# A change to a kernel

A Trainium2 kernel in Tile for eight cores. Each change is traced through the code before it is run; then its result is given, and at the end why.

## The inputs

From the reference program:

~~~python
D_MODEL = 1024
BATCH = 1
SEQ = 256
DEPTH = 2
EXPAND = 2
MIX_W = EXPAND * D_MODEL
A_W = MIX_W // 2
B_W = MIX_W - A_W
POOL_WINDOWS = (2, 4, 8, 16)
POOL_GROUPS = len(POOL_WINDOWS)
POOL_CH = A_W // POOL_GROUPS
CONV_K = 31
IN0_W = A_W + 2 * B_W + MIX_W
HEAD_DIM = 64
N_HEADS = D_MODEL // HEAD_DIM
ATT_W = N_HEADS * HEAD_DIM
IN1_W = 4 * ATT_W
MOBA_BLOCK = 256
MOBA_TOPK = 3
Q_CHUNK = 32
N_EVEN = (DEPTH + 1) // 2
N_ODD = DEPTH // 2
EPS = 1e-6
kernel_name = "hybrid_pool_conformer_moba_block"
_drawn_inputs = setup_float32
def setup_float32(seed: int = 0) -> dict:
    key = jax.random.key(0)
    ks = jax.random.split(key, 20)
    f32 = jnp.float32
    nrm = lambda k, shape, scale: jax.random.normal(k, shape, f32) * scale
    return {
        "x": nrm(ks[0], (BATCH, SEQ, D_MODEL), 1.0),
        "norm0_g": 1.0 + nrm(ks[1], (N_EVEN, D_MODEL), 0.05),
        "w_in0": nrm(ks[2], (N_EVEN, D_MODEL, IN0_W), D_MODEL ** -0.5),
        "pool_w": nrm(ks[3], (N_EVEN, POOL_GROUPS, POOL_CH, POOL_CH), POOL_CH ** -0.5),
        "pool_scale": 1.0 + nrm(ks[4], (N_EVEN, A_W), 0.1),
        "conv_w": nrm(ks[5], (N_EVEN, CONV_K, B_W), CONV_K ** -0.5),
        "conv_b": nrm(ks[6], (N_EVEN, B_W), 0.02),
        "cnorm_g": 1.0 + nrm(ks[7], (N_EVEN, B_W), 0.05),
        "cnorm_b": nrm(ks[8], (N_EVEN, B_W), 0.02),
        "w_out0": nrm(ks[9], (N_EVEN, MIX_W, D_MODEL), 0.5 * MIX_W ** -0.5),
        "norm1_g": 1.0 + nrm(ks[10], (N_ODD, D_MODEL), 0.05),
        "w_in1": nrm(ks[11], (N_ODD, D_MODEL, IN1_W), D_MODEL ** -0.5),
        "q_norm_g": 1.0 + nrm(ks[12], (N_ODD, HEAD_DIM), 0.05),
        "k_norm_g": 1.0 + nrm(ks[13], (N_ODD, HEAD_DIM), 0.05),
        "w_out1": nrm(ks[14], (N_ODD, ATT_W, D_MODEL), 0.5 * ATT_W ** -0.5),
    }
def setup_float32(seed=0):
    import zlib
    import numpy as np
    out = dict(_drawn_inputs(seed))
    spreads = {}
    factors = {'norm0_g': 3.293,
     'pool_scale': 3.115,
     'conv_b': 8.0,
     'cnorm_g': 7.703,
     'cnorm_b': 8.0,
     'norm1_g': 6.1,
     'q_norm_g': 8.0,
     'k_norm_g': 8.0}
    for name, (base, spread) in spreads.items():
        noise = np.random.default_rng([zlib.crc32(name.encode()), seed]).standard_normal(out[name].shape)
        drawn = base * np.exp(spread * noise) if base else spread * noise
        out[name] = __import__('jax').numpy.asarray(drawn.astype(out[name].dtype))
    for name, factor in factors.items():
        out[name] = (out[name] * factor).astype(out[name].dtype)
    return out
def setup_inputs():
    return {k: jnp.asarray(v).astype(jnp.bfloat16) for k, v in setup_float32(0).items()}
~~~

## The kernel

This version passes the check below.

~~~python
import numpy as np
import ml_dtypes
from concourse import mybir
import concourse.bass as bass
F16 = mybir.dt.float16
BF = mybir.dt.bfloat16
F32 = mybir.dt.float32
ALU = mybir.AluOpType
ACT = mybir.ActivationFunctionType
AX = mybir.AxisListType
CORES = ("core_a", "core_b", "hbm")
EPS = 1e-6
SC = 16.0
NEG = -1e30
def input_shard_spec():
    return {
        "pool_w": (None, ("core_a", "core_b"), None, "hbm"),
        "pool_scale": (None, CORES),
        "conv_w": (None, None, CORES),
        "conv_b": (None, CORES),
        "cnorm_g": (None, CORES),
        "cnorm_b": (None, CORES),
        "w_out0": (None, None, CORES),
        "norm1_g": (None, CORES),
        "w_out1": (None, None, CORES),
    }
def _constants():
    bf = ml_dtypes.bfloat16
    pool = np.zeros((4, 256, 256), np.float32)
    for g, w in enumerate((2, 4, 8, 16)):
        for t in range(256):
            lo = max(t + 1 - w, 0)
            pool[g, lo:t + 1, t] += 1.0 / (t + 1 - lo)
            pool[g, t, t] -= 1.0
    slopes = np.exp2(-8.0 * np.arange(1, 17, dtype=np.float32) / 16).astype(np.float32)
    ab = slopes[:, None] * np.arange(256, dtype=np.float32)[None, :]
    hi = ab.astype(bf)
    mid = (ab - hi.astype(np.float32)).astype(bf)
    lo_ = (ab - hi.astype(np.float32) - mid.astype(np.float32)).astype(bf)
    row = np.stack([hi, mid, lo_], 0).reshape(3, 8, 512).transpose(1, 0, 2).copy()
    return pool.astype(np.float16), row
def kernel(tc, ins, outs):
    nc = tc.nc
    out = outs[0]
    pool_np, row_np = _constants()
    pm_d = nc.inline_tensor(pool_np, name="cst_pm")
    row_d = nc.inline_tensor(row_np, name="cst_row")
    V, A, P, G, S = nc.vector, nc.scalar, nc.tensor, nc.gpsimd, nc.sync
    with tc.sbuf_pool(name="sb", bufs=1) as sb, tc.psum_pool(name="ps", bufs=7) as pp, \
            tc.psum_pool(name="pw", bufs=1) as pwp:
        def T(shape, dt, name):
            return sb.tile(shape, dt, name=name)
        def PS(shape, dt=F32):
            return pp.tile(shape, dt, name="psum", tag="psum")
        stall = T([128, 8, 4], F32, "stall")
        s1all = T([128, 8, 2], F32, "s1all")
        ya_all = [T([128, 8, 128], F16, f"ya_all{n}") for n in range(2)]
        yb_all = [T([128, 8, 128], F16, f"yb_all{n}") for n in range(2)]
        h1 = [T([128, 8, 128], F16, f"h1_{n}") for n in range(2)]
        y1all = [T([128, 8, 128], F16, f"y1all{n}") for n in range(2)]
        oall = [T([64, 8, 128], BF, f"oall{n}") for n in range(4)]
        bufs = [stall, s1all] + ya_all + yb_all + h1 + y1all + oall
        with tc.collective(replica_groups=[list(range(8))], shared_outs=[b[:] for b in bufs], sems=len(bufs)) as cc, \
                tc.manual_schedule():
            sems = list(cc.sems)
            def gather(dst, src, spread=False):
                r = sems.pop()
                if spread:
                    inc = cc.remote_dma_broadcast_einops(dst[:], src, remote_sem=r, repeat="R (a k) f -> S (R a) k f", sizes={"k": 8})
                else:
                    inc = cc.remote_dma_broadcast_einops(dst[:], src, remote_sem=r, repeat="R p f -> S p R f")
                cc.wait_inc(r, inc, acquire=[dst[:]])
            hs = [slice(0, 128), slice(128, 256)]
            c1 = [slice(0, 1), slice(1, 2)]
            xt = T([128, 2, 1024], BF, "xt")
            xr = ins["x"][0].rearrange("(n p) d -> p n d", p=128)
            S.dma_start(out=xt[:, :, 0:512], in_=xr[:, :, 0:512])
            pid = S.partition_id()
            rows_a = T([8, 128], BF, "rows_a")
            A.dma_start(out=rows_a[:], in_=ins["norm0_g"][0].rearrange("(k p) -> k p", p=128))
            A.dma_start(out=xt[:, :, 512:1024], in_=xr[:, :, 512:1024])
            rows_b = T([31, 128], BF, "rows_b")
            A.dma_start(out=rows_b[:], in_=ins["conv_w"][0])
            A.preload_act_table_set("silu_and_others")
            wrm = T([128, 256], BF, "wrm")
            V.memset(wrm[:], 0.0)
            pdum = pwp.tile([128, 256], F32, name="pdum")
            def warm(n):
                for _ in range(n):
                    P.matmul(pdum[:], lhsT=wrm[:, 0:128], rhs=wrm[:], start=True, stop=True, skip_group_check=True)
            idf = T([128, 128], F32, "idf")
            G.memset(idf[:], 1.0)
            G.affine_select(out=idf[:], in_=idf[:], pattern=[[-1, 128]], compare_op=ALU.is_equal, fill=0.0, base=0, channel_multiplier=1)
            idb = T([128, 128], BF, "idb")
            V.tensor_copy(idb[:], idf[:])
            zi = T([128, 164], F16, "zi")
            V.memset(zi[:], 0.0)
            idh = zi[:, 30:158]
            V.tensor_copy(idh, idf[:])
            id4 = T([128, 32], BF, "id4")
            for q in range(4):
                sl = slice(q * 32, q * 32 + 32)
                V.tensor_copy(id4[sl, :], idf[sl, sl])
            nhalf = T([128, 2], F32, "nhalf")
            V.memset(nhalf[:], -0.5)
            onesf = T([128, 1], F32, "onesf")
            V.memset(onesf[:], 1.0)
            ones3 = T([128, 128], BF, "ones3")
            V.memset(ones3[:], 1.0)
            onesh = T([128, 128], F16, "onesh")
            V.memset(onesh[:], 1.0)
            win = ins["w_in0"][0].rearrange("(k p) (c n) -> p k c n", p=128, c=5)
            wb = T([128, 8, 2, 128], BF, "wb")
            for lo in (0, 4):
                for c in (1, 0):
                    S.dma_start(out=wb[:, lo:lo + 4, c], in_=win[:, lo:lo + 4, 1 + c, bass.ds(pid * 128, 128)])
            wa = T([128, 8, 256], BF, "wa")
            for lo in (0, 4):
                S.dma_start(out=wa[:, lo:lo + 4], in_=win[:, lo:lo + 4, 0, bass.ds((pid // 2) * 256, 256)])
            wz = T([128, 2, 8, 128], BF, "wz")
            pw = T([128, 2, 128], BF, "pw")
            pm = T([128, 2, 256], F16, "pm")
            for j in range(2):
                for lo in (0, 4):
                    S.dma_start(out=wz[:, j, lo:lo + 4], in_=win[:, lo:lo + 4, 3 + j, bass.ds(pid * 128, 128)])
                if j == 0:
                    S.dma_start(out=pw[:], in_=ins["pool_w"][0, 0].rearrange("(p j) e -> p j e", j=2))
                    S.dma_start(out=pm[:], in_=pm_d[bass.ds(pid // 2, 1)].rearrange("o (j p) t -> p (o j) t", p=128))
            wo0 = T([128, 2, 8, 128], BF, "wo0")
            win1 = ins["w_in1"][0].rearrange("(k p) (c n) -> p k c n", p=128, c=4)
            w1 = T([128, 4, 8, 128], BF, "w1")
            wo1 = T([128, 8, 128], BF, "wo1")
            alr = T([128, 512], BF, "alr")
            G.memset(alr[:], 0.0)
            def load_wo0(j):
                S.dma_start(out=wo0[:, j], in_=ins["w_out0"][0, j * 1024:(j + 1) * 1024].rearrange("(p k) d -> p k d", k=8))
            def load_w1(c, lo, n=4, gate=True):
                if gate:
                    V.memset(w1[0:1, c, lo, 0:1], 0.0)
                S.dma_start(out=w1[:, c, lo:lo + n], in_=win1[:, lo:lo + n, c, bass.ds(pid * 128, 128)])
            load_wo0(1)
            S.dma_start(out=alr[0:3, :], in_=row_d[bass.ds(pid, 1)].rearrange("o r k -> r (o k)"))
            load_w1(0, 0, 4, False)
            rows_d = T([1, 128], BF, "rows_d")
            G.dma_start(out=rows_d[:], in_=ins["conv_b"][:, :])
            rows_c = T([6, 128], BF, "rows_c")
            for j, nm_ in enumerate(["cnorm_g", "cnorm_b", "pool_scale", "norm1_g"]):
                G.dma_start(out=rows_c[j:j + 1, :], in_=ins[nm_][:, :])
            for j, nm_ in enumerate(["q_norm_g", "k_norm_g"]):
                G.dma_start(out=rows_c[4 + j:5 + j, :].rearrange("o (h d) -> o h d", h=2), in_=ins[nm_][:, :].unsqueeze(1).to_broadcast([1, 2, 64]))
            warm(11)
            pss = PS([128, 8], BF)
            P.transpose(pss[:], rows_a[:], idb[0:8, 0:8])
            g0 = T([128, 8], F32, "g0")
            V.tensor_scalar(out=g0[:], in0=pss[:], scalar1=1.0 / SC, scalar2=None, op0=ALU.mult)
            ssq = T([128, 2, 2], F32, "ssq")
            junk = T([128, 4, 512], BF, "junk")
            hT = T([128, 8, 256], F16, "hT")
            pst = []
            psw = None
            def evict(k):
                V.tensor_scalar(out=hT[:, k], in0=pst[k // 2][:, k % 2], scalar1=g0[:, k:k + 1], scalar2=None, op0=ALU.mult)
            for d in range(2):
                for k in range(4 * d, 4 * d + 4):
                    if k % 2 == 0:
                        pst.append(PS([128, 2, 256], BF))
                    for n in range(2):
                        P.transpose(pst[k // 2][:, k % 2, hs[n]], xt[:, n, k * 128:(k + 1) * 128], idb[:])
                if d == 0:
                    psw = PS([128, 33])
                    for b in range(4):
                        for q in range(4):
                            P.matmul(psw[32 * q:32 * q + 32, 8 * b:8 * b + 8], lhsT=rows_b[:, 32 * b:32 * b + 32], rhs=idb[0:31, q:q + 29:4], start=True, stop=True, skip_group_check=True)
                for n in range(2):
                    A.activation(junk[:, 2 * d + n], xt[:, n, d * 512:(d + 1) * 512], ACT.Square, scale=1.0 / 256, accum_out=ssq[:, d, n:n + 1])
            P.matmul(psw[:, 32:33], lhsT=rows_d[:], rhs=ones3[0:1, 0:1], start=True, stop=True, skip_group_check=True)
            for k in range(6):
                evict(k)
            ms = T([128, 2], F32, "ms")
            V.scalar_tensor_tensor(out=ms[:], in0=ssq[:, 0], scalar=4 * EPS / (SC * SC), in1=ssq[:, 1], op0=ALU.add, op1=ALU.add)
            evict(6)
            evict(7)
            r0h = T([128, 2], F32, "r0h")
            G.tensor_tensor(out=r0h[:], in0=ms[:], in1=nhalf[:], op=ALU.pow)
            pidg = G.partition_id()
            xc = T([128, 2, 128], BF, "xc")
            G.tensor_copy(xc[:], xt[:, :, bass.ds(pidg * 128, 128)])
            mkq = T([128, 4, 128], BF, "mkq")
            G.memset(mkq[:], 0.0)
            G.affine_select(out=mkq[:, 2:4], in_=mkq[:, 2:4], pattern=[[0, 2], [1, 128]], compare_op=ALU.is_ge, fill=NEG, base=0, channel_multiplier=-1)
            mqk = T([128, 2, 2, 128], BF, "mqk")
            G.memset(mqk[:], 0.0)
            G.affine_select(out=mqk[:, :, 1], in_=mqk[:, :, 1], pattern=[[0, 2], [-1, 128]], compare_op=ALU.is_ge, fill=NEG, base=0, channel_multiplier=1)
            w4 = T([128, 8, 4], BF, "w4")
            cbias = T([128, 1], F32, "cbias")
            V.tensor_copy(w4[:].rearrange("p i b -> p b i"), psw[:, 0:32].rearrange("p (b i) -> p b i", b=4))
            V.tensor_copy(cbias[:], psw[:, 32:33])
            dg = T([128, 32, 32], BF, "dg")
            def diag(lo, hi):
                V.tensor_tensor(out=dg[:, lo:hi], in0=id4[:].unsqueeze(1).to_broadcast([128, hi - lo, 32]), in1=w4[:].rearrange("p i b -> p (i b)")[:, lo:hi].unsqueeze(2).to_broadcast([128, hi - lo, 32]), op=ALU.mult)
            pbb = [PS([128, 2, 128]) for n in range(2)]
            for k in range(4):
                for n in range(2):
                    P.matmul(pbb[n][:], lhsT=hT[:, k, hs[n]], rhs=wb[:, k], start=(k == 0), stop=False, skip_group_check=True)
            for c in (1, 0):
                for k in range(4, 8):
                    for n in range(2):
                        P.matmul(pbb[n][:, c], lhsT=hT[:, k, hs[n]], rhs=wb[:, k, c], start=False, stop=(k == 7), skip_group_check=True)
            pu = [PS([128, 284]) for b in range(4)]
            diag(0, 32)
            th = T([128, 2, 128], F32, "th")
            uT = T([128, 2, 128], F16, "uT")
            zir = T([128, 2, 164], F16, "zir")
            for n in range(2):
                A.activation(th[:, n], pbb[n][:, 1], ACT.Tanh, scale=r0h[:, c1[n]])
                V.tensor_scalar(out=zir[:, n], in0=zi[:], scalar1=r0h[:, c1[n]], scalar2=None, op0=ALU.mult)
            for n in range(2):
                V.scalar_tensor_tensor(out=uT[:, n], in0=th[:, n], scalar=1.0, in1=pbb[n][:, 0], op0=ALU.add, op1=ALU.mult)
            psa = []
            def aproj(j, lo, hi):
                if lo == 0:
                    psa.append(PS([128, 256]))
                for k in range(lo, hi):
                    P.matmul(psa[j][:], lhsT=wa[:, k, j::2], rhs=hT[:, k], start=(k == 0), stop=(k == 7))
            aproj(0, 0, 4)
            psr = PS([128, 256])
            for n in range(2):
                P.matmul(psr[:, hs[n]], lhsT=onesh[:], rhs=zir[:, n, 30:158], start=True, stop=True)
            warm(1)
            u4 = T([128, 4, 284], F16, "u4")
            for b in range(4):
                for n in range(2):
                    for q in range(4):
                        sl = slice(q, 158) if n == 0 else slice(30, 156 + q)
                        lo = 0 if n == 0 else 158 - q
                        P.matmul(pu[b][32 * q:32 * q + 32, lo:lo + sl.stop - sl.start], lhsT=uT[:, n, 32 * b:32 * b + 32], rhs=zir[:, n, sl], start=True, stop=True, skip_group_check=True)
                if b % 2 == 0:
                    V.tensor_copy(u4[:, b], pu[b][:, 0:284])
                else:
                    A.copy(u4[:, b], pu[b][:, 0:284])
            aproj(0, 4, 8)
            a16 = T([128, 2, 256], F16, "a16")
            A.copy(a16[:, 0], psa[0][:])
            rb = T([128, 256], F32, "rb")
            A.activation(rb[:], psr[:], ACT.Copy, scale=2.0)
            pc = [PS([128, 128]) for n in range(2)]
            for n in range(2):
                for i in range(8):
                    for b in range(4):
                        P.matmul(pc[n][32 * b:32 * b + 32, :], lhsT=dg[:, 4 * i + b], rhs=u4[:, b, 4 * i + n * 128:4 * i + n * 128 + 128], start=(i == 0), stop=(i == 7), skip_group_check=True)
            c16 = T([128, 2, 128], F16, "c16")
            csq = T([128, 2, 128], BF, "csq")
            for n in range(2):
                V.tensor_scalar(out=c16[:, n], in0=pc[n][:], scalar1=cbias[:], scalar2=None, op0=ALU.add)
            A.activation(csq[:, 0], c16[:, 0], ACT.Square)
            V.tensor_tensor(out=csq[:, 1], in0=c16[:, 1], in1=c16[:, 1], op=ALU.mult)
            idb16 = T([128, 128], BF, "idb16")
            V.tensor_scalar(out=idb16[:], in0=idf[:], scalar1=1.0 / SC, scalar2=None, op0=ALU.mult)
            z = T([128, 2, 256], F32, "z")
            sz = T([128, 2, 256], F32, "sz")
            tot = T([128, 2, 2], F32, "tot")
            qv = T([128, 3, 2], F32, "qv")
            vv = T([128, 2], F32, "vv")
            mean = T([128, 2], F32, "mean")
            rs = T([128, 2], F32, "rs")
            ln = T([128, 2, 128], F16, "ln")
            yb = T([128, 2, 128], F32, "yb")
            y = T([128, 2, 256], F16, "y")
            b16 = T([128, 2, 128], F16, "b16")
            psz = {}
            def zproj(j, lo, hi):
                if lo == 0:
                    psz[j] = PS([128, 256])
                for k in range(lo, hi):
                    P.matmul(psz[j][:], lhsT=wz[:, j, k], rhs=hT[:, k], start=(k == 0), stop=(k == 7))
            def zact(j, cols=slice(0, 256)):
                V.tensor_tensor(out=z[:, j, cols], in0=psz[j][:, cols], in1=rb[:, cols], op=ALU.mult)
                A.activation(sz[:, j, cols], z[:, j, cols], ACT.Silu)
            st = T([128, 4], F32, "st")
            pst4 = PS([128, 4])
            def stat(n):
                P.matmul(pst4[:, n:n + 1], lhsT=c16[:, n], rhs=onesh[:, 0:1], start=True, stop=True, skip_group_check=True)
            def statq(n):
                P.matmul(pst4[:, 2 + n:3 + n], lhsT=csq[:, n], rhs=ones3[:, 0:1], start=True, stop=True, skip_group_check=True)
            aproj(1, 0, 4)
            stat(0)
            statq(0)
            stat(1)
            aproj(1, 4, 5)
            statq(1)
            V.tensor_copy(st[:], pst4[:])
            gather(stall, st[:])
            V.memset(wo0[0:1, 0, 0, 0:1], 0.0)
            load_wo0(0)
            load_w1(0, 4)
            load_w1(1, 0)
            load_w1(1, 4, 2)
            aproj(1, 5, 8)
            psv = PS([128, 6], BF)
            P.transpose(psv[:], rows_c[:], idb[0:6, 0:6])
            vec = T([128, 6], F32, "vec")
            V.tensor_copy(vec[:], psv[:])
            cng, cnb, psc, g1, qkg = (T([128, 1], F32, nm) for nm in ("cng", "cnb", "psc", "g1", "qkg"))
            V.tensor_scalar(out=cng[:], in0=vec[:, 0:1], scalar1=32.0, scalar2=None, op0=ALU.mult)
            V.tensor_copy(cnb[:], vec[:, 1:2])
            V.tensor_scalar(out=psc[:], in0=vec[:, 2:3], scalar1=2.0 / SC, scalar2=None, op0=ALU.mult)
            V.tensor_copy(g1[:], vec[:, 3:4])
            V.scalar_tensor_tensor(out=qkg[:], in0=vec[:, 4:5], scalar=0.125, in1=vec[:, 5:6], op0=ALU.mult, op1=ALU.mult)
            A.copy(a16[:, 1], psa[1][:])
            zproj(0, 0, 4)
            psb = [PS([128, 128]) for n in range(2)]
            for n in range(2):
                for j in range(2):
                    P.matmul(psb[n][:], lhsT=a16[:, j, hs[n]], rhs=pw[:, j], start=(j == 0), stop=(j == 1))
                A.activation(b16[:, n], psb[n][:], ACT.Copy, scale=r0h[:, c1[n]])
            zproj(0, 4, 8)
            V.tensor_reduce(out=tot[:].rearrange("p a b -> p (a b)"), in_=stall[:].rearrange("p r f -> p f r"), axis=AX.X, op=ALU.add)
            V.scalar_tensor_tensor(out=qv[:, 0], in0=tot[:, 0], scalar=-1.0 / 1024, in1=tot[:, 0], op0=ALU.mult, op1=ALU.mult)
            V.tensor_scalar(out=qv[:, 1], in0=tot[:, 1], scalar1=-1.0, scalar2=None, op0=ALU.mult)
            V.tensor_scalar(out=qv[:, 2], in0=tot[:, 1], scalar1=1024 * EPS, scalar2=None, op0=ALU.add)
            for n in range(2):
                V.tensor_scalar(out=vv[:, c1[n]], in0=qv[:, 0, c1[n]], scalar1=qv[:, 1, c1[n]], scalar2=qv[:, 2, c1[n]], op0=ALU.max, op1=ALU.add)
            G.tensor_tensor(out=rs[:], in0=vv[:], in1=nhalf[:], op=ALU.pow)
            V.tensor_scalar(out=mean[:], in0=tot[:, 0], scalar1=1.0 / 1024, scalar2=None, op0=ALU.mult)
            pcT = PS([128, 2, 128], F16)
            for n in range(2):
                P.transpose(pcT[:, n], c16[:, n], idh)
            zact(0)
            zproj(1, 0, 3)
            psy = PS([128, 256])
            for n in range(2):
                P.matmul(psy[:], lhsT=b16[:, n], rhs=pm[:, n], start=(n == 0), stop=(n == 1))
            zproj(1, 3, 6)
            def yaout(n):
                V.scalar_tensor_tensor(out=y[:, 0, hs[n]], in0=psy[:, hs[n]], scalar=psc[:], in1=sz[:, 0, hs[n]], op0=ALU.mult, op1=ALU.mult)
                gather(ya_all[n], y[:, 0, hs[n]], True)
            def ybout(n):
                V.scalar_tensor_tensor(out=y[:, 1, hs[n]], in0=yb[:, n], scalar=1.0 / SC, in1=sz[:, 1, hs[n]], op0=ALU.mult, op1=ALU.mult)
                gather(yb_all[n], y[:, 1, hs[n]], True)
            def lnorm(n):
                V.tensor_scalar(out=ln[:, n], in0=pcT[:, n], scalar1=mean[:, c1[n]], scalar2=rs[:, c1[n]], op0=ALU.subtract, op1=ALU.mult)
            def lntr(n):
                P.transpose(ptn[:, n], ln[:, n], idh)
            def lnact(n):
                A.activation(yb[:, n], ptn[:, n], ACT.Silu, scale=cng[:], bias=cnb[:])
            t1 = T([128, 2], F32, "t1")
            et1 = T([128, 2], F32, "et1")
            lt = T([128, 2], F32, "lt")
            r1 = T([128, 2], F32, "r1")
            qsq = T([128, 2, 256], F32, "qsq")
            qm = T([128, 2, 4], F32, "qm")
            qr = T([128, 2, 4], F32, "qr")
            qk16 = T([128, 2, 2, 128], F16, "qk16")
            ex = T([128, 2, 128], F32, "ex")
            zr = T([128, 2, 128], F32, "zr")
            sz1 = T([128, 2, 128], F32, "sz1")
            kT = T([128, 256], F16, "kT")
            nm = T([128, 2, 2], BF, "nm")
            rl = T([128, 2, 2], F32, "rl")
            y1 = T([128, 2, 128], F16, "y1")
            y1T = T([128, 2, 128], F16, "y1T")
            o16 = T([128, 2, 128], BF, "o16")
            pT = [T([128, n + 1, 2, 128], F16, f"pT{n}") for n in range(2)]
            ptt = {}
            pq, pz, pv, pt, pS, pe, po, pf = ({} for _ in range(8))
            def qkproj(n):
                pq[n] = PS([128, 2, 128])
                for k in range(8):
                    P.matmul(pq[n][:], lhsT=h1[n][:, k], rhs=w1[:, 0:2, k], start=(k == 0), stop=(k == 7))
            def proj1(n, d, c):
                if d is pz:
                    d[n] = pdum[:, hs[n]]
                else:
                    d[n] = PS([128, 128])[:]
                for k in range(8):
                    P.matmul(d[n], lhsT=h1[n][:, k], rhs=w1[:, c, k], start=(k == 0), stop=(k == 7), skip_group_check=True)
            def n_sq(n):
                A.activation(qsq[:, n], pq[n][:].rearrange("p a b -> p (a b)"), ACT.Square)
            def n_red(n):
                V.tensor_reduce(out=qm[:, n], in_=qsq[:, n].rearrange("p (a d) -> p a d", d=64), axis=AX.X, op=ALU.add)
            def n_ln(n):
                A.activation(qm[:, n], qm[:, n], ACT.Ln, scale=1.0 / 64, bias=et1[:, c1[n]])
            def n_exp(n):
                A.activation(qr[:, n], qm[:, n], ACT.Exp, scale=-0.5)
            def n_mul(n):
                V.tensor_tensor(
                    out=qk16[:, n].rearrange("p c (h d) -> p (c h) d", d=64),
                    in0=pq[n][:].rearrange("p c (h d) -> p (c h) d", d=64),
                    in1=qr[:, n].unsqueeze(2).to_broadcast([128, 4, 64]), op=ALU.mult)
            def qktr_pe(n):
                if n == 0:
                    ptt[1] = PS([128, 2, 128], F16)
                ptt[0, n] = PS([128, 128], F16)
                P.transpose(ptt[1][:, n], qk16[:, n, 1], idh)
                P.transpose(ptt[0, n][:], qk16[:, n, 0], idh)
            def qktr_kev(n):
                A.copy(kT[:, hs[n]], ptt[1][:, n])
            def qktr_qev(n):
                for h in range(2):
                    sl = slice(h * 64, h * 64 + 64)
                    V.tensor_scalar(out=qT[sl, n, h], in0=ptt[0, n][sl, :], scalar1=qkg[sl], scalar2=None, op0=ALU.mult)
            def s_pre(n):
                w = 128 * (n + 1)
                pS[n] = PS([128, 2, w])
                P.matmul(pS[n][:], lhsT=idb[:], rhs=mqk[:, :, 1 - n:2].rearrange("p h a b -> p h (a b)"), start=True, stop=False, skip_group_check=True)
                P.matmul(pS[n][:], lhsT=ones3[:], rhs=alr[:].rearrange("r (h k) -> r h k", h=2)[:, :, 0:w], start=False, stop=False, skip_group_check=True)
            def s_mm(n):
                for h in range(2):
                    P.matmul(pS[n][:, h], lhsT=qT[:, n, h], rhs=kT[:, 0:128 * (n + 1)], start=False, stop=(h == 1), skip_group_check=True)
            def s_max(n):
                V.tensor_reduce(out=nm[:, n], in_=pS[n][:], axis=AX.X, op=ALU.max, negate=True)
            def e_pre(n):
                pe[n] = PS([128, n + 1, 2, 128])
                P.matmul(pe[n][:].rearrange("p j h q -> p (j h) q"), lhsT=idb[:], rhs=mkq[:, 2 - 2 * n:4], start=True, stop=False, skip_group_check=True)
                for j in range(n + 1):
                    for h in range(2):
                        P.matmul(pe[n][:, j, h], lhsT=alr[:, h * 256 + j * 128:h * 256 + (j + 1) * 128], rhs=ones3[:], start=False, stop=False, skip_group_check=True)
            def e_mm(n):
                for j in range(n + 1):
                    P.matmul(pe[n][:, j], lhsT=kT[:, hs[j]], rhs=qT[:, n], start=False, stop=False, skip_group_check=True)
            def e_max_pe(n):
                for j in range(n + 1):
                    for h in range(2):
                        P.matmul(pe[n][:, j, h], lhsT=nm[:, n, h:h + 1].to_broadcast([128, 128]), rhs=idb[:], start=False, stop=True, skip_group_check=True)
            def e_exp(n):
                A.activation(pT[n][:], pe[n][:], ACT.Exp)
            def vcopy(n):
                V.tensor_scalar(out=v16[:, n, :, 0:64], in0=pv[n].rearrange("p (h d) -> p h d", d=64), scalar1=r1[:, c1[n]], scalar2=None, op0=ALU.mult)
            def zrelu(n):
                A.activation(zr[:, n], pz[n], ACT.Relu, scale=r1[:, c1[n]], bias=c40[:, 0:1])
            def zsig1():
                A.activation(ex[:], zr[:], ACT.Exp, scale=-1.0, bias=c40[:, 0:1])
                G.tensor_scalar(out=zr[:], in0=zr[:], scalar1=-40.0, scalar2=None, op0=ALU.add)
            def zsig2():
                A.activation(ex[:], ex[:], ACT.Ln, bias=1.0)
            def zsig3():
                A.activation(ex[:], ex[:], ACT.Exp, scale=-1.0, bias=c40[:, 1:2])
            def zmul(n):
                G.tensor_tensor(out=sz1[:, n], in0=zr[:, n], in1=ex[:, n], op=ALU.mult)
            def pvmm(n):
                po[n] = PS([128, 2, 65])
                for h in range(2):
                    for j in range(n + 1):
                        P.matmul(po[n][:, h], lhsT=pT[n][:, j, h], rhs=v16[:, j, h], start=(j == 0), stop=(j == n))
            def y1out(n):
                V.reciprocal(rl[:, n].unsqueeze(2), po[n][:, :, 64:65])
                for h in range(2):
                    V.scalar_tensor_tensor(out=y1[:, n, h * 64:(h + 1) * 64], in0=po[n][:, h, 0:64], scalar=rl[:, n, h:h + 1], in1=sz1[:, n, h * 64:(h + 1) * 64], op0=ALU.mult, op1=ALU.mult)
            def y1send(n):
                py = PS([128, 128], F16)
                P.transpose(py[:], y1[:, n], idh)
                if n == 0:
                    A.copy(y1T[:, n], py[:])
                else:
                    V.tensor_copy(y1T[:, n], py[:])
                gather(y1all[n], y1T[:, n], True)
            def out_pre(n):
                pf[n] = PS([128, 128])
                P.matmul(pf[n][:], lhsT=x1[:, hs[n]], rhs=idf[:], start=True, stop=False)
            def outproj(n):
                for k in range(8):
                    P.matmul(pf[n][:], lhsT=y1all[n][:, k], rhs=wo1[:, k], start=False, stop=(k == 7))
                V.tensor_scalar(out=o16[:, n], in0=pf[n][:], scalar1=SC, scalar2=None, op0=ALU.mult)
                for a in range(2):
                    gather(oall[2 * n + a], o16[a * 64:a * 64 + 64, n])
                for a in range(2):
                    q = 2 * n + a
                    (S, A)[a].dma_start(out=out[0, q * 64:q * 64 + 64, :], in_=oall[q][:].rearrange("p r c -> p (r c)"))
            x1 = T([128, 256], F32, "x1")
            x1sq = T([128, 256], BF, "x1sq")
            h1c = T([128, 256], F16, "h1c")
            s1 = T([128, 2], F32, "s1")
            ptn = PS([128, 2, 128], F16)
            lnorm(0)
            lntr(0)
            zproj(1, 6, 8)
            lnact(0)
            yaout(0)
            s_pre(1)
            e_pre(1)
            ps1 = [PS([128, 128])]
            P.matmul(ps1[0][:], lhsT=xc[:, 0], rhs=idb16[:], start=True, stop=False, skip_group_check=True)
            zact(1, hs[0])
            lnorm(1)
            lntr(1)
            ybout(0)
            lnact(1)
            zact(1, hs[1])
            yaout(1)
            ybout(1)
            load_w1(1, 6, 2)
            ps1.append(PS([128, 128]))
            P.matmul(ps1[1][:], lhsT=xc[:, 1], rhs=idb16[:], start=True, stop=False, skip_group_check=True)
            A.preload_act_table_set("natural_log_exp_and_others")
            v16 = T([128, 2, 2, 65], F16, "v16")
            V.memset(v16[:, :, :, 64:65], 1.0)
            qT = T([128, 2, 2, 128], F16, "qT")
            V.memset(qT[:], 0.0)
            c40 = T([128, 2], F32, "c40")
            V.memset(c40[:, 0:1], 40.0)
            V.memset(c40[:, 1:2], -float(np.log(SC)))
            for n in range(2):
                p = ps1[n]
                for k in range(8):
                    P.matmul(p[:], lhsT=wo0[:, 0, k], rhs=ya_all[n][:, k], start=False, stop=False, skip_group_check=True)
                if n == 0:
                    warm(2)
                for k in range(8):
                    P.matmul(p[:], lhsT=wo0[:, 1, k], rhs=yb_all[n][:, k], start=False, stop=(k == 7), skip_group_check=True)
                A.activation(h1c[:, hs[n]], p[:], ACT.Copy, scale=g1[:])
                gather(h1[n], h1c[:, hs[n]])
                V.tensor_copy(x1[:, hs[n]], p[:])
                V.tensor_tensor(out=x1sq[:, hs[n]], in0=x1[:, hs[n]], in1=x1[:, hs[n]], op=ALU.mult)
                if n == 0:
                    load_w1(3, 0)
            s_pre(0)
            warm(2)
            ps2 = PS([128, 2])
            for n in range(2):
                P.matmul(ps2[:, c1[n]], lhsT=x1sq[:, hs[n]], rhs=ones3[:, 0:1], start=True, stop=True)
            V.tensor_copy(s1[:], ps2[:])
            gather(s1all, s1[:])
            load_w1(3, 4)
            load_w1(2, 0)
            load_w1(2, 4)
            V.memset(wo1[0:1, 0, 0:1], 0.0)
            S.dma_start(out=wo1[:], in_=ins["w_out1"][0].rearrange("(p k) d -> p k d", k=8))
            V.tensor_reduce(out=t1[:], in_=s1all[:].rearrange("p r f -> p f r"), axis=AX.X, op=ALU.add)
            V.tensor_scalar(out=et1[:], in0=t1[:], scalar1=EPS / 1024, scalar2=EPS * EPS / (SC * SC), op0=ALU.mult, op1=ALU.add)
            V.tensor_scalar(out=t1[:], in0=t1[:], scalar1=1.0 / 1024, scalar2=EPS / (SC * SC), op0=ALU.mult, op1=ALU.add)
            qkproj(0)
            n_sq(0)
            n_red(0)
            qkproj(1)
            A.activation(lt[:], t1[:], ACT.Ln)
            n_ln(0)
            n_sq(1)
            n_exp(0)
            n_red(1)
            n_mul(0)
            n_ln(1)
            n_exp(1)
            A.activation(r1[:], lt[:], ACT.Exp, scale=-0.5)
            proj1(0, pz, 3)
            proj1(1, pz, 3)
            qktr_pe(0)
            qktr_kev(0)
            n_mul(1)
            zrelu(0)
            qktr_qev(0)
            e_pre(0)
            qktr_pe(1)
            qktr_kev(1)
            zrelu(1)
            qktr_qev(1)
            zsig1()
            proj1(0, pv, 2)
            s_mm(0)
            e_mm(0)
            s_max(0)
            zsig2()
            s_mm(1)
            e_mm(1)
            s_max(1)
            e_max_pe(0)
            proj1(1, pv, 2)
            e_exp(0)
            zsig3()
            zmul(0)
            zmul(1)
            e_max_pe(1)
            e_exp(1)
            vcopy(0)
            vcopy(1)
            pvmm(0)
            y1out(0)
            out_pre(0)
            pvmm(1)
            y1send(0)
            y1out(1)
            out_pre(1)
            y1send(1)
            warm(7)
            outproj(0)
            warm(1)
            outproj(1)
~~~

## The check

Each version is built for the chip and then run in the instruction-level simulator with its race detector on. The run must end, and the outputs must be finite and agree with the reference within bounds. A version can fail by a data race, a semaphore race, a deadlock, NaN or inf, wrong values, a read of memory that it has not written, or a refusal by the build. The simulator fills memory that was never written with NaN and refuses most reads of bytes that still belong to an earlier tile. Tile gives a tile its slot at its first write; tiles of one tag take their slots in the order in which the code first writes them, while other ready work may be reordered; a deadlock over slots is found when the kernel is built. The race detector takes semaphore waits and drains, with what follows from them, as order. Queue order serves between TensorE's matmuls and transposes, except in the row-tile case below; on another engine it does not order a compute instruction's write after an earlier compute instruction's read, whatever the distance. It also counts as data races, when nothing orders them, two engines on one PSUM bank and 32-partition quadrant, reads included; two matmuls from different row tiles of one tiling mode into one bank and quadrant; and two Pool instructions in which different Q7 cores both read or both write the same 16 partitions, the cores being counted from each operand's start partition. A wait on an engine's compute instruction covers its earlier compute instructions. Most reads of SBUF or PSUM bytes last written under another tensor's name are refused, padding included.

## Change 1, to the kernel above

~~~diff
--- before.py
+++ after.py
@@ -58,7 +58,7 @@
         yb_all = [T([128, 8, 128], F16, f"yb_all{n}") for n in range(2)]
         h1 = [T([128, 8, 128], F16, f"h1_{n}") for n in range(2)]
         y1all = [T([128, 8, 128], F16, f"y1all{n}") for n in range(2)]
-        oall = [T([64, 8, 128], BF, f"oall{n}") for n in range(4)]
+        oall = [T([128 if n == 0 else 64, 8, 128], BF, f"oall{n}") for n in range(3)]
         bufs = [stall, s1all] + ya_all + yb_all + h1 + y1all + oall
         with tc.collective(replica_groups=[list(range(8))], shared_outs=[b[:] for b in bufs], sems=len(bufs)) as cc, \
                 tc.manual_schedule():
@@ -259,7 +259,7 @@
             z = T([128, 2, 256], F32, "z")
             sz = T([128, 2, 256], F32, "sz")
             tot = T([128, 2, 2], F32, "tot")
-            qv = T([128, 3, 2], F32, "qv")
+            qv = T([128, 1, 2], F32, "qv")
             vv = T([128, 2], F32, "vv")
             mean = T([128, 2], F32, "mean")
             rs = T([128, 2], F32, "rs")
@@ -303,9 +303,6 @@
             cng, cnb, psc, g1, qkg = (T([128, 1], F32, nm) for nm in ("cng", "cnb", "psc", "g1", "qkg"))
             V.tensor_scalar(out=cng[:], in0=vec[:, 0:1], scalar1=32.0, scalar2=None, op0=ALU.mult)
             V.tensor_copy(cnb[:], vec[:, 1:2])
-            V.tensor_scalar(out=psc[:], in0=vec[:, 2:3], scalar1=2.0 / SC, scalar2=None, op0=ALU.mult)
-            V.tensor_copy(g1[:], vec[:, 3:4])
-            V.scalar_tensor_tensor(out=qkg[:], in0=vec[:, 4:5], scalar=0.125, in1=vec[:, 5:6], op0=ALU.mult, op1=ALU.mult)
             A.copy(a16[:, 1], psa[1][:])
             zproj(0, 0, 4)
             psb = [PS([128, 128]) for n in range(2)]
@@ -316,12 +313,13 @@
             zproj(0, 4, 8)
             V.tensor_reduce(out=tot[:].rearrange("p a b -> p (a b)"), in_=stall[:].rearrange("p r f -> p f r"), axis=AX.X, op=ALU.add)
             V.scalar_tensor_tensor(out=qv[:, 0], in0=tot[:, 0], scalar=-1.0 / 1024, in1=tot[:, 0], op0=ALU.mult, op1=ALU.mult)
-            V.tensor_scalar(out=qv[:, 1], in0=tot[:, 1], scalar1=-1.0, scalar2=None, op0=ALU.mult)
-            V.tensor_scalar(out=qv[:, 2], in0=tot[:, 1], scalar1=1024 * EPS, scalar2=None, op0=ALU.add)
-            for n in range(2):
-                V.tensor_scalar(out=vv[:, c1[n]], in0=qv[:, 0, c1[n]], scalar1=qv[:, 1, c1[n]], scalar2=qv[:, 2, c1[n]], op0=ALU.max, op1=ALU.add)
+            V.tensor_tensor(out=vv[:], in0=qv[:, 0], in1=tot[:, 1], op=ALU.add)
+            V.tensor_scalar(out=vv[:], in0=vv[:], scalar1=0.0, scalar2=1024 * EPS, op0=ALU.max, op1=ALU.add)
             G.tensor_tensor(out=rs[:], in0=vv[:], in1=nhalf[:], op=ALU.pow)
             V.tensor_scalar(out=mean[:], in0=tot[:, 0], scalar1=1.0 / 1024, scalar2=None, op0=ALU.mult)
+            V.tensor_scalar(out=psc[:], in0=vec[:, 2:3], scalar1=2.0 / SC, scalar2=None, op0=ALU.mult)
+            V.tensor_copy(g1[:], vec[:, 3:4])
+            V.scalar_tensor_tensor(out=qkg[:], in0=vec[:, 4:5], scalar=0.125, in1=vec[:, 5:6], op0=ALU.mult, op1=ALU.mult)
             pcT = PS([128, 2, 128], F16)
             for n in range(2):
                 P.transpose(pcT[:, n], c16[:, n], idh)
@@ -362,6 +360,7 @@
             o16 = T([128, 2, 128], BF, "o16")
             pT = [T([128, n + 1, 2, 128], F16, f"pT{n}") for n in range(2)]
             ptt = {}
+            pse0 = []
             pq, pz, pv, pt, pS, pe, po, pf = ({} for _ in range(8))
             def qkproj(n):
                 pq[n] = PS([128, 2, 128])
@@ -401,17 +400,19 @@
                     V.tensor_scalar(out=qT[sl, n, h], in0=ptt[0, n][sl, :], scalar1=qkg[sl], scalar2=None, op0=ALU.mult)
             def s_pre(n):
                 w = 128 * (n + 1)
-                pS[n] = PS([128, 2, w])
-                P.matmul(pS[n][:], lhsT=idb[:], rhs=mqk[:, :, 1 - n:2].rearrange("p h a b -> p h (a b)"), start=True, stop=False, skip_group_check=True)
-                P.matmul(pS[n][:], lhsT=ones3[:], rhs=alr[:].rearrange("r (h k) -> r h k", h=2)[:, :, 0:w], start=False, stop=False, skip_group_check=True)
+                if n == 0:
+                    pse0.append(PS([128, 2, 2, 128]))
+                pS[n] = pse0[0][:, 0] if n == 0 else PS([128, 2, w])[:]
+                P.matmul(pS[n], lhsT=idb[:], rhs=mqk[:, :, 1 - n:2].rearrange("p h a b -> p h (a b)"), start=True, stop=False, skip_group_check=True)
+                P.matmul(pS[n], lhsT=ones3[:], rhs=alr[:].rearrange("r (h k) -> r h k", h=2)[:, :, 0:w], start=False, stop=False, skip_group_check=True)
             def s_mm(n):
                 for h in range(2):
                     P.matmul(pS[n][:, h], lhsT=qT[:, n, h], rhs=kT[:, 0:128 * (n + 1)], start=False, stop=(h == 1), skip_group_check=True)
             def s_max(n):
-                V.tensor_reduce(out=nm[:, n], in_=pS[n][:], axis=AX.X, op=ALU.max, negate=True)
+                V.tensor_reduce(out=nm[:, n], in_=pS[n], axis=AX.X, op=ALU.max, negate=True)
             def e_pre(n):
-                pe[n] = PS([128, n + 1, 2, 128])
-                P.matmul(pe[n][:].rearrange("p j h q -> p (j h) q"), lhsT=idb[:], rhs=mkq[:, 2 - 2 * n:4], start=True, stop=False, skip_group_check=True)
+                pe[n] = pse0[0][:, 1:2] if n == 0 else PS([128, n + 1, 2, 128])[:]
+                P.matmul(pe[n].rearrange("p j h q -> p (j h) q"), lhsT=idb[:], rhs=mkq[:, 2 - 2 * n:4], start=(n == 1), stop=False, skip_group_check=True)
                 for j in range(n + 1):
                     for h in range(2):
                         P.matmul(pe[n][:, j, h], lhsT=alr[:, h * 256 + j * 128:h * 256 + (j + 1) * 128], rhs=ones3[:], start=False, stop=False, skip_group_check=True)
@@ -423,7 +424,7 @@
                     for h in range(2):
                         P.matmul(pe[n][:, j, h], lhsT=nm[:, n, h:h + 1].to_broadcast([128, 128]), rhs=idb[:], start=False, stop=True, skip_group_check=True)
             def e_exp(n):
-                A.activation(pT[n][:], pe[n][:], ACT.Exp)
+                A.activation(pT[n][:], pe[n], ACT.Exp)
             def vcopy(n):
                 V.tensor_scalar(out=v16[:, n, :, 0:64], in0=pv[n].rearrange("p (h d) -> p h d", d=64), scalar1=r1[:, c1[n]], scalar2=None, op0=ALU.mult)
             def zrelu(n):
@@ -461,11 +462,14 @@
                 for k in range(8):
                     P.matmul(pf[n][:], lhsT=y1all[n][:, k], rhs=wo1[:, k], start=False, stop=(k == 7))
                 V.tensor_scalar(out=o16[:, n], in0=pf[n][:], scalar1=SC, scalar2=None, op0=ALU.mult)
-                for a in range(2):
-                    gather(oall[2 * n + a], o16[a * 64:a * 64 + 64, n])
-                for a in range(2):
-                    q = 2 * n + a
-                    (S, A)[a].dma_start(out=out[0, q * 64:q * 64 + 64, :], in_=oall[q][:].rearrange("p r c -> p (r c)"))
+                if n == 0:
+                    gather(oall[0], o16[:, 0])
+                    S.dma_start(out=out[0, 0:128, :], in_=oall[0][:].rearrange("p r c -> p (r c)"))
+                else:
+                    for a in range(2):
+                        gather(oall[1 + a], o16[a * 64:a * 64 + 64, 1])
+                    for a in range(2):
+                        (A, S)[a].dma_start(out=out[0, 128 + a * 64:192 + a * 64, :], in_=oall[1 + a][:].rearrange("p r c -> p (r c)"))
             x1 = T([128, 256], F32, "x1")
             x1sq = T([128, 256], BF, "x1sq")
             h1c = T([128, 256], F16, "h1c")
@@ -507,10 +511,9 @@
                     warm(2)
                 for k in range(8):
                     P.matmul(p[:], lhsT=wo0[:, 1, k], rhs=yb_all[n][:, k], start=False, stop=(k == 7), skip_group_check=True)
-                A.activation(h1c[:, hs[n]], p[:], ACT.Copy, scale=g1[:])
+                V.tensor_scalar(out=h1c[:, hs[n]], in0=p[:], scalar1=g1[:], scalar2=None, op0=ALU.mult)
                 gather(h1[n], h1c[:, hs[n]])
-                V.tensor_copy(x1[:, hs[n]], p[:])
-                V.tensor_tensor(out=x1sq[:, hs[n]], in0=x1[:, hs[n]], in1=x1[:, hs[n]], op=ALU.mult)
+                A.activation(x1sq[:, hs[n]], p[:], ACT.Square)
                 if n == 0:
                     load_w1(3, 0)
             s_pre(0)
@@ -525,6 +528,8 @@
             load_w1(2, 4)
             V.memset(wo1[0:1, 0, 0:1], 0.0)
             S.dma_start(out=wo1[:], in_=ins["w_out1"][0].rearrange("(p k) d -> p k d", k=8))
+            for n in range(2):
+                V.tensor_copy(x1[:, hs[n]], ps1[n][:])
             V.tensor_reduce(out=t1[:], in_=s1all[:].rearrange("p r f -> p f r"), axis=AX.X, op=ALU.add)
             V.tensor_scalar(out=et1[:], in0=t1[:], scalar1=EPS / 1024, scalar2=EPS * EPS / (SC * SC), op0=ALU.mult, op1=ALU.add)
             V.tensor_scalar(out=t1[:], in0=t1[:], scalar1=1.0 / 1024, scalar2=EPS / (SC * SC), op0=ALU.mult, op1=ALU.add)
@@ -564,8 +569,8 @@
             s_max(1)
             e_max_pe(0)
             proj1(1, pv, 2)
+            zsig3()
             e_exp(0)
-            zsig3()
             zmul(0)
             zmul(1)
             e_max_pe(1)
~~~

### Trace

**Step 1. Hunks in order.**
- `oall` becomes three buffers, [128,8,128] plus two of [64,8,128]. `bufs` and the `sems` count follow.
- `qv` shrinks to [128,1,2].
- `psc`, `g1` and `qkg` leave their old place.
- `vv` is now formed by an add and then an in-place max/add; the three vectors reappear after `mean`.
- `pse0` is a new list.
- `s_pre`, `s_mm`, `s_max`, `e_pre`: `pS[0]` and `pe[0]` become halves of one [128,2,2,128] PSUM tile. `pS` and `pe` now hold access patterns. `e_pre(0)` loses its start flag.
- `e_exp` drops one `[:]`.
- `outproj`: one 128-partition gather for n=0, two 64-partition gathers for n=1, with three stores.
- The x1 loop: `h1c` moves to Vector, and `x1sq` to Scalar straight from `p`.
- The `x1` copies move behind the `s1all` gather.
- `zsig3` moves ahead of `e_exp(0)`.

**Step 2. Collective buffers and semaphores.** `bufs` has 2 + 2·4 + 3 = 13 entries, so `sems=len(bufs)` gives 13. The gathers are stall 1, ya 2, yb 2, h1 2, s1all 1, y1 2, oall 1+2: thirteen pops for thirteen semaphores. `gather(oall[0], o16[:, 0])` maps a [128,128] source through "R p f -> S p R f" into [128,8,128], where R=8 and p=128. The n=1 sources are [64,128], into [64,8,128]. The shapes agree. Per-partition space falls from 4·2048 to 3·2048 bytes.

**Step 3. Output coverage.** Rows 0:128 come from `oall[0]` on S. At a=0, `128 + a * 64:192 + a * 64` is 128:192, from `oall[1]` on A. At a=1 it is 192:256, from `oall[2]` on S. All 256 rows are written once. Each store follows the gather whose `cc.wait_inc(r, inc, acquire=[dst[:]])` acquires its source. The n=1 write to `o16` is to `[:, 1]`, disjoint from the half being sent. S has no load queued behind the first store that anything else needs. This closes in bounds.

**Step 4. Variance.** Before: max(−s²/1024, −q) + (q + 1024·EPS). Now `qv[:, 0]` is −s²/1024, `vv` becomes that plus `tot[:, 1]`, then max with 0 and plus 1024·EPS. These are the same expression. Does the in-place Vector read see stale bytes? The Vector page says the drain alone does not make a same-engine read-after-write safe. The dependency goes through the named tile `vv`, and Tile emits the semaphores for such pairs. Only `qv[:, 0]` remains in use, so the smaller tile is never overrun. The Pool `pow` reads `vv` after its second write in code order. It holds.

**Step 5. Moved vectors.** First readers: `psc` in `yaout(0)`, `g1` in the `h1c` line, `qkg` in `qktr_qev(0)`. All three come after the new place. `vec` is written earlier by `V.tensor_copy(vec[:], psv[:])` and is not rewritten. Nothing is read unwritten.

**Step 6. Shared bank: written bits.** The tile is 2·2·128·4 = 2048 bytes, one bank. `s_pre(0)` writes columns 0–255 with `start=True`. By the Trainium skill's PSUM page that clears the bits of the whole 2 KiB bank on every written quadrant; M=128, so on all four. The second matmul accumulates on 0–255. Then `e_pre(0)` writes `pse0[0][:, 1:2]`, columns 256–511, with `start=(n == 1)` false. The bits there are clear, so it overwrites with the mask and sets them; the two `alr` matmuls and `e_mm(0)` add. No later matmul in this bank carries a start, so the score half keeps its bits too. Could NaN or an earlier tile's data be added? The mask matmul covers all 256 columns (`mkq[:, 2:4]`, 2·128) before anything adds.

**Step 7. Shared bank: shapes and order of definition.** `pS[0]` is [128,2,128], against rhs `mqk[:, :, 1:2]` folded to [128,2,128]. `pe[0]` is [128,1,2,128], folded to [128,2,128]; `pT[0]` is [128,1,2,128]. `e_pre(1)` runs first but takes the `PS(...)` branch, so `pse0[0]` is not evaluated there. `s_pre(0)` fills `pse0` before `e_pre(0)`. `s_max` and `e_exp` use the patterns without `[:]`. The names resolve.

**Step 8. Shared bank: collisions.** Does Vector's `s_max(0)` read columns 0–255 while TensorE writes 256–511? The PSUM page calls that a collision even at disjoint columns. The order is `s_mm(0)`, `e_mm(0)`, `s_max(0)`, then `s_mm(1)` and `e_mm(1)` in other banks, then `e_max_pe(0)`. Tile serializes any same-bank pair of two engines within one tensor, so `s_max(0)` waits for `e_mm(0)`. `e_max_pe(0)` reads `nm`, which `s_max(0)` writes, so it waits as well. `e_exp(0)` on Scalar waits for `e_max_pe(0)`, and so for the Vector read behind it. The score read happens while the other half is still accumulating; the PSUM page allows a synchronised read in mid-group, and these matmuls carry `skip_group_check=True`.

**Step 9. x1 loop.** `V.tensor_scalar(out=h1c..., in0=p[:], scalar1=g1[:])` reads fp32 PSUM with a [128,1] fp32 scalar: legal. `A.activation(x1sq..., p[:], ACT.Square)` reads the same bank from Scalar. The earlier code had this Scalar/Vector pair too; the closing fact is that both reads are of one tile, which Tile serializes. `x1sq` is written before the `ps2` matmuls. Square is also used by `n_sq` under the same preloaded set. `x1` is now written just before the `t1` reduction; its only remaining reader is `out_pre`, near the end.

**Step 10. Slots, seven of tag psum.** Both `ps1` tiles now live until the late copies.
- At `ps1[0]`: `pcT`, `psz[1]`, `psy`, `ptn`, `pS[1]`, `pe[1]`, `ps1[0]`, seven as before.
- At `ps1[1]`: the first four are finished, leaving four live.
- At `pse0`: five. At `ps2`: six.
- After the `s1` and `x1` copies: `pS[1]`, `pe[1]`, `pse0`, three.
- `pq[0]`, `pq[1]`: five. In `qktr_pe(0)`, `pq[0]` ended at `n_mul(0)`, so `ptt[1]` and `ptt[0,0]` make six.
- `e_pre(0)` takes none. `qktr_pe(1)`: `pS[1]`, `pe[1]`, `pse0`, `ptt[1]`, `ptt[0,1]`, five.
- `pv[0]`: four. Later tiles find more room.

Every release precedes the need in code order. The copies of `x1` depend only on finished `ps1` sums, not on the remote data. No cycle forms.

**Step 11. zsig3 ahead of e_exp(0).** `zsig3` rewrites `ex` after `zsig2`; `e_exp(0)` touches `pe[0]` and `pT[0]` only. `zmul(0)` still follows `zsig3`. TensorE's `e_max_pe(0)` waits on nothing from `zsig3`. The swap only moves time.

**Step 12. Weighing.** No fault was found. The riskiest new access is the unstarted first matmul of `e_pre(0)` into the half-bank beside `pS[0]`. It is closed by the `start=True` of `s_pre(0)`, which clears the whole bank, and by Tile's same-bank ordering around `s_max(0)`. What doubt remains lies in the builder's handling of the two interleaved groups. The forecast is that the version passes.

Verdict before the run: it passes the check (chance of passing: 88 in 100).

### Result

The version passed the check.

## Why change 1 passed

A near version produced NaN or inf:

~~~text
concourse.bass_interp.WorkerFailure: Worker process crashed during simulation: 1 (exit code 1), 2 (exit code 1), 3 (exit code 1), 4 (exit code 1), 5 (exit code 1), 6 (exit code 1), 7 (exit code 1), 8 (exit code 1)
Worker 1 raised bass_rust.NonfiniteError: the PE array's copy of I-785's weights has 150 nonfinite elements, 0.91552734375%
(The other workers' errors are in this exception's `raised`, and on stderr.)
~~~

From that version to this one:

~~~diff
--- before.py
+++ after.py
@@ -413,5 +413,5 @@
             def e_pre(n):
                 pe[n] = pse0[0][:, 1:2] if n == 0 else PS([128, n + 1, 2, 128])[:]
-                P.matmul(pe[n].rearrange("p j h q -> p (j h) q"), lhsT=idb[:], rhs=mkq[:, 2 - 2 * n:4], start=True, stop=False, skip_group_check=True)
+                P.matmul(pe[n].rearrange("p j h q -> p (j h) q"), lhsT=idb[:], rhs=mkq[:, 2 - 2 * n:4], start=(n == 1), stop=False, skip_group_check=True)
                 for j in range(n + 1):
                     for h in range(2):
~~~

The easiest place to break is the bank that `pS[0]` and `pe[0]` now share: `pse0[0]` is [128, 2, 2, 128] fp32, 2048 bytes per partition. `s_pre(0)` puts mask and bias in columns 0–255, `e_pre(0)` fills 256–511, and only later does `s_mm(0)` add scores with `start=False`.

The deciding rule is the Trainium skill's, on its PSUM page: a first matmul clears the written-bits of the whole bank in each written quadrant, and a matmul without the flag adds where the bit is set and overwrites where it is clear. `start=(n == 1)` makes `e_pre(0)` unflagged, so the score half keeps its bits. Its own half, cleared by `s_pre(0)`, is overwritten by the `mkq` matmul, then added to.

In the near version, `start=True` there cleared the score half's bits. `s_mm(0)` then replaced mask and bias, and `s_max(0)` took the maximum of bare scores, while `pe[0]` still held the bias. With slope 2^-0.5 the bias reaches about 90 at key 127; an exponent above about 11 overflows the fp16 `pT[0]`.

The message fits: 150 of 16384 is 0.91552734375%, one 128×128 stationary operand, likely `pT[0][:, 0, h]` in `pvmm(0)`. The message does not name the tile.

On a chip. No chip run of this version is shown, and a pass in the simulator leaves that open.

The trace in hindsight. The forecast was right. Step 6 decided it: `start=True` in `s_pre(0)` clears the bank, and the unflagged `e_pre(0)` leaves the score half's bits alone. Step 8 adds the order between Vector's read and TensorE's writes.

One clause of step 10 is false: "not on the remote data". The `ps1` sums multiply `ya_all[n]` and `yb_all[n]`, which arrive by gather. Its slot counts recount correctly, so its conclusion stands.

Step 12's doubt about "the builder's handling of the two interleaved groups" was a guess about the builder; the pass settles it for the build and the simulator.

To carry over. When two accumulation groups that are open at once are moved into one PSUM bank and quadrant, check every start flag issued between the first write of one group and its last accumulation: only the first matmul of the two groups may carry it.
